# A change to a kernel

A Trainium2 kernel in Tile. Each change is traced through the code before it is run; then its result is given, and at the end why.

## The inputs

From the reference program:

~~~python
D_MODEL = 1024
BATCH = 1
SEQ = 256
DEPTH = 2
GRID_W = 64
CTX_LEN = 256
N_MIXERS = 4
GROUP_W = D_MODEL // N_MIXERS
HEAD_DIM = 64
N_HEADS = GROUP_W // HEAD_DIM
CONV_W = 4
CONV_PAD = (CONV_W // 2, CONV_W - 1 - CONV_W // 2)
LRU_C = 8.0
RWKV_LORA_W = 32
RWKV_LORA_A = 32
RWKV_LORA_G = 64
RWKV_GN_EPS = 64e-5
CHUNK = 64
D_FF = 2816
N_EXPERTS = 8
TOP_K = 2
D_FF_EXPERT = 1408
MOE_BLOCK = 256
N_DENSE = (DEPTH + 1) // 2
N_MOE = DEPTH // 2
EPS = 1e-6
A_COLS = 2 * GROUP_W
B_COLS = 3 * GROUP_W + 2 * RWKV_LORA_W + 2 * RWKV_LORA_A + RWKV_LORA_G
C_COLS = 4 * GROUP_W + 4 * N_HEADS
D_COLS = 4 * GROUP_W + 4 * N_HEADS
OFF_B = A_COLS
OFF_C = OFF_B + B_COLS
OFF_D = OFF_C + C_COLS
IN_COLS = OFF_D + D_COLS
kernel_name = 'hybrid_group_diffusion_trunk'
_first_inputs = setup_inputs
_narrow_inputs = setup_inputs
~~~

The reference program's inputs, by name, type and shape:

~~~text
x: float32 [1, 256, 1024]
c: float32 [1, 1024]
ctx: float32 [1, 256, 1024]
c_ctx: float32 [1024]
mod_w: float32 [2, 1024, 6144]
mod_b: float32 [2, 6144]
norm_mix_g: float32 [2, 1024]
norm_ffn_g: float32 [2, 1024]
w_in: float32 [2, 1024, 3552]
w_out: float32 [2, 1024, 1024]
lru_conv_w: float32 [2, 4, 256]
lru_conv_b: float32 [2, 256]
lru_w_a: float32 [2, 2, 4, 64, 64]
lru_b_a: float32 [2, 2, 256]
lru_w_x: float32 [2, 2, 4, 64, 64]
lru_b_x: float32 [2, 2, 256]
lru_lambda: float32 [2, 2, 256]
rwkv_mu: float32 [2, 2, 960]
rwkv_w_up: float32 [2, 2, 32, 256]
rwkv_w0: float32 [2, 2, 256]
rwkv_a_up: float32 [2, 2, 32, 256]
rwkv_a0: float32 [2, 2, 256]
rwkv_g_up: float32 [2, 64, 256]
rwkv_k_k: float32 [2, 256]
rwkv_k_a: float32 [2, 256]
rwkv_r_k: float32 [2, 256]
rwkv_ln_g: float32 [2, 256]
rwkv_ln_b: float32 [2, 256]
mlstm_i_b: float32 [2, 2, 4]
mlstm_f_b: float32 [2, 2, 4]
mlstm_norm_g: float32 [2, 256]
gdn_conv_w: float32 [2, 4, 768]
gdn_a_log: float32 [2, 2, 4]
gdn_dt_bias: float32 [2, 2, 4]
gdn_norm_g: float32 [2, 256]
ffn_w_gate: float32 [1, 1024, 2816]
ffn_w_up: float32 [1, 1024, 2816]
ffn_w_down: float32 [1, 2816, 1024]
moe_router: float32 [1, 1024, 8]
moe_w_gate: float32 [1, 8, 1024, 1408]
moe_w_up: float32 [1, 8, 1024, 1408]
moe_w_down: float32 [1, 8, 1408, 1024]
final_norm_g: float32 [1024]
~~~

## The kernel

This version passes the check below. Parts that the changes do not touch are left out, as marked.

~~~python
import math
from contextlib import ExitStack
import numpy as np
import concourse.bass as bass
import concourse.tile as tile
from concourse import mybir
from concourse._compat import with_exitstack
F32 = mybir.dt.float32
F32R = mybir.dt.float32r
BF = mybir.dt.bfloat16
I32 = mybir.dt.int32
AF = mybir.ActivationFunctionType
ALU = mybir.AluOpType
AX = mybir.AxisListType
PSUM = bass.MemoryType.PSUM
DRAM = bass.MemoryType.DRAM
P = 128
L = 2
D = 1024
T = 256
G = 256
H = 4
HD = 64
GRID = 64
ROWS = T // GRID
DFF = 2816
NE = 8
DFE = 1408
NFT = DFF // P
NFE = DFE // P
EPS = 1e-6
GN_EPS = 64e-5
HW_ = 0.5 * math.exp(-0.5)
NEG = -1e30
# ... lines 35 to 40 stand in the diff
    rng = lambda a, n: list(range(a, a + n))
    m += rng(OFF_B + 768, 128)
    misc = rng(OFF_B + 896, 64)
    for d in range(2):
        misc += rng(OFF_C + 1024 + (2 + d) * 4, 4)
        misc += rng(OFF_D + 1024 + d * 4, 4)
        misc += rng(OFF_D + 1024 + (2 + d) * 4, 4)
        misc += rng(OFF_C + 1024 + d * 4, 4)
        misc += [-1] * 16
    m += misc
    m += rng(OFF_B, 768)
    m += rng(OFF_D, 1024)
# ... lines 53 to 57 left out
NT_IN = 28
PVN = {}
# ... lines 60 to 69 left out
def _consts():
    cols, off = [], 0
    def add(name, a):
        nonlocal off
        a = np.asarray(a, np.float32).reshape(P, -1)
        CSTN[name] = (off, a.shape[1])
        cols.append(a)
        off += a.shape[1]
    p = np.arange(P)
    q = p % 64
    i = np.arange(64)
    add("ident", np.eye(P))
    add("id2", q[:, None] == i[None])
    add("bones", (p[:, None] // 64 == p[None, :] // 64))
    add("ind2", p[:, None] // 64 == np.arange(2)[None])
# ... lines 85 to 88 left out
    add("id16", np.arange(32)[None, None, :] == 2 * np.arange(16)[None, :, None] + ((p % 32) // 16)[:, None, None])
    t = np.arange(T)
# ... lines 91 to 120 left out
    add("one", np.full((P, 1), 1.0))
    add("half", np.full((P, 1), 0.5))
    return np.concatenate(cols, 1)
CST = _consts()
def _negmasks():
    p = np.arange(P)
    q, i = (p % 64)[:, None], np.arange(64)[None]
    pi, ii = p[:, None], p[None]
    g = np.where(np.stack([q <= i, q >= i], 1), 0.0, NEG)
    m = np.where(np.stack([pi <= ii, pi >= ii], 1), 0.0, NEG)
    return np.concatenate([g.reshape(P, -1), m.reshape(P, -1)], 1).astype(np.float32)
CSTM = _negmasks()
def cat(t, off, ap):
    b = t[:] if not isinstance(t, bass.AP) else t
    return bass.AP(tensor=b.tensor, offset=b.offset + off, ap=[list(b.ap[0])] + [list(a) for a in ap])
# ... lines 136 to 139 left out
def iter_chain(name, first, second):
    for _ in first:
        yield name + "0"
    for _ in second():
        yield name + "1"
class Trunk:
    def __init__(self, ctx, tc, t, dbg=None):
# ... lines 147 to 162 left out
        self.ident = self.k("ident")
        self.bones = self.k("bones")
        self.one = self.k("one")
        self.ind2 = self.k("ind2")
        self.identr = self.cp.tile([P, P], F32R, name="identr")
        nc.scalar.copy(self.identr, self.ident)
# ... lines 169 to 173 left out
    def ph(self, label):
        pass
    def nm(self, b):
        self.n += 1
        return f"{b}_{self.n}"
# ... lines 179 to 184 left out
    def ps(self, i=None, shape=(P, 512)):
        if i is None:
            i = self.turn1 = 1 - self.turn1
        return self.pm.tile(list(shape), F32, name=self.nm("pc"), tag=f"pc{i}", bufs=1)
    def ps2(self, i=None):
        if i is None:
            i = self.turn2 = 1 - self.turn2
        return self.pm.tile([P, 2, 512], F32, name=self.nm("pm"), tag=f"pm{i}", bufs=1)
    def pjt(self, n="pj"):
        return self.pj.tile([P, 512], F32, name=self.nm(n), tag="pj")
    turn1 = turn2 = 0
    def mm(self, out, lhsT, rhs, start=True, stop=True):
        self.nc.tensor.matmul(out, lhsT, rhs, start=start, stop=stop)
# ... lines 198 to 200 left out
    def wsplit(self, src, k, n, tag="w"):
        nc = self.nc
        w = self.w32p.tile([P, self.WMAX[0]], F32, name=self.nm("w"), tag="w32", bufs=self.WB[0])
        hi = self.wp.tile([P, self.WMAX[1]], F32R, name=self.nm("whi"), tag="whi", bufs=self.WB[1])
        lo = self.wp.tile([P, self.WMAX[1]], F32R, name=self.nm("wlo"), tag="wlo", bufs=self.WB[1])
        w, hi, lo = w[:, 0:k * n], hi[:, 0:k * n], lo[:, 0:k * n]
        nc.sync.dma_start(w.rearrange("p (k n) -> p k n", k=k), src)
        nc.scalar.copy(hi, w)
        nc.vector.tensor_sub(lo, w, hi.bitcast(F32))
        return hi.rearrange("p (k n) -> p k n", k=k), lo.rearrange("p (k n) -> p k n", k=k)
# ... lines 211 to 214 left out
    def mm3(self, out, wh, wl, xh, xl, first, last):
        self.mm(out, wh, xh, start=first, stop=False)
        self.mm(out, wh, xl, start=False, stop=False)
        self.mm(out, wl, xh, start=False, stop=last)
# ... lines 219 to 231 left out
    def mod_block(self, l, j, wide=False):
        self.ph(f'mod{l}')
        nc = self.nc
        ps = self.pjt()
        for k in range(8):
            n = 4 if wide else 2
            for q in range(4 // n):
                if wide:
                    w = self.wk.tile([P, 1024], F32, name=self.nm("mw"), tag="mw", bufs=16)
                else:
                    w = self.w32p.tile([P, self.WMAX[0]], F32, name=self.nm("mw"), tag="w32", bufs=self.WB[0])
# ... lines 243 to 249 left out
        sb = self.w32p.tile([P, self.WMAX[0]], F32, name=self.nm("msb"), tag="w32", bufs=self.WB[0])[:, 0:256]
        nc.vector.tensor_copy(sb, ps[:, 0:256])
        tp = self.pjt()
        for q in range(2):
            nc.tensor.transpose(tp[:, 128 * q:128 * q + 128], sb[:, 128 * q:128 * q + 128], self.ident)
        m = self.modt[l]
        out = cat(m, 8 * j * 2, [[2, 2], [4, 4], [1, 2]])
        src = cat(tp, 0, [[128, 2], [32, 4], [1, 2]])
        o, _ = PVN["modb"]
        b = cat(self.pvt[l], o + 8 * j, [[1, 2], [2, 4], [0, 2]])
        nc.vector.tensor_tensor(out, src, b, op=ALU.add)
# ... lines 261 to 266 left out
        ps = self.ps(side)
# ... lines 268 to 270 left out
    def rsqrt_tiny(self, src, n, scale, eps, side=0, wide=()):
        nc = self.nc
        x, y, w, xh = (self.sm((P, 16), f"rq{i}{side}", 1)[:, 0:n] for i in range(4))
        nc.vector.tensor_scalar(x, src, scale, eps, op0=ALU.mult, op1=ALU.add)
        nc.vector.tensor_scalar(xh, x, -0.5, None, op0=ALU.mult)
        nc.vector.tensor_scalar(y.bitcast(I32), x.bitcast(I32), 1, None, op0=ALU.logical_shift_right)
        nc.vector.tensor_scalar(y.bitcast(I32), y.bitcast(I32), -1, 0x5F3759DF, op0=ALU.mult, op1=ALU.add)
        for it in range(3):
            nc.vector.tensor_tensor(w, y, y, op=ALU.mult)
            nc.vector.tensor_tensor(w, w, xh, op=ALU.mult)
            if wide and it == 2:
                for i, o in enumerate(wide):
# ... lines 283 to 287 left out
    def parts(self, x, n):
        h, lo = self.sm((P, n), "pth", 2, F32R), self.sm((P, n), "ptl", 2, F32R)
# ... lines 290 to 292 left out
    def col_bcast(self, out, parts, j):
        for i, x in enumerate(parts):
            self.mm(out, cat(x, j, [[0, out.shape[0]]]), self.identr, i == 0, i == 1)
    def stat_add(self, k, lo):
        nc = self.nc
        x = self.xT[:, k, lo:512]
        if k == 0:
            self.nacc = self.wk.tile([P, 512], F32, name=self.nm("nacc"), tag="nacc", bufs=1)
            nc.scalar.activation(self.nacc[:, lo:512], x, AF.Square)
            return
        sq = self.wk.tile([P, 512], F32, name=self.nm("nsq"), tag="nsq", bufs=2)
        nc.scalar.activation(sq[:, lo:512], x, AF.Square)
        nc.vector.tensor_tensor(self.nacc[:, lo:512], self.nacc[:, lo:512], sq[:, lo:512], op=ALU.add)
    def rms_rows(self, lo):
        ps = self.ps()
        n = (512 - lo) // 128
        for b in range(n):
            self.mm(ps[:, b:b + 1], self.nacc[:, lo + 128 * b:lo + 128 * b + 128], self.one)
        rn = self.parts(self.rsqrt_tiny(ps[:, 0:n], n, 1.0 / D, EPS), n)
        ps = self.ps()
# ... lines 313 to 315 left out
    def norm(self, l, gname, isc, ish, lo, rs, h32=None):
# ... lines 317 to 319 left out
        for s in range(lo // 256, 2):
            gas[s] = self.sm((P, 8), "nga", 2)
            nc.vector.scalar_tensor_tensor(gas[s], self.modv(l, isc, s), 1.0, self.pv(l, gname, 0, 8),
                                           op0=ALU.add, op1=ALU.mult)
        for k in range(8):
            t = self.wk.tile([P, 512], F32, name=self.nm("nt"), tag="nt", bufs=3)
            nc.vector.tensor_tensor(t[:, lo:512], self.xT[:, k, lo:512], rs[:, lo:512], op=ALU.mult)
            for s in range(lo // 256, 2):
                o = t[:, 256 * s:256 * s + 256]
                ga, sh = gas[s][:, k:k + 1], self.modc(l, ish, s, k)
                if s == 0 and k % 2:
                    nc.vector.tensor_scalar(o, o, ga, sh, op0=ALU.mult, op1=ALU.add)
                else:
                    nc.scalar.activation(o if h32 is None else h32[:, k], o, AF.Identity, scale=ga, bias=sh)
            if h32 is None:
                nc.scalar.copy(self.hh[:, k, lo:512], t[:, lo:512])
                nc.vector.tensor_sub(self.hl[:, k, lo:512], t[:, lo:512], self.hh[:, k, lo:512].bitcast(F32))
    def inproj(self, l, tiles, evac, lat_only=()):
        if sorted(tiles[0:4]) == list(range(4)):
            pss = [self.pjt() for _ in range(2)] + [self.ps(), self.ps()]
            for k in range(8):
                wh, wl = self.wsplit(self.t["w_in0"][l, :, k], 4, P)
                for i in range(4):
                    tl, lo = tiles[i], 256 if i in lat_only else 0
                    self.mm3(pss[i][:, lo:512], wh[:, tl], wl[:, tl], self.hh[:, k, lo:512], self.hl[:, k, lo:512],
# ... lines 345 to 350 left out
        for i, tl in enumerate(tiles):
            if tl < 4:
                continue
            ps = self.pjt()
            lo = 256 if i in lat_only else 0
            for k in range(8):
                if k % 4 == 0:
                    wh, wl = self.wsplit(self.t["w_in"][l, tl - 4, :, k:k + 4], 4, P)
                self.mm3(ps[:, lo:512], wh[:, k % 4], wl[:, k % 4], self.hh[:, k, lo:512], self.hl[:, k, lo:512],
# ... lines 360 to 409 left out
        A.update(c0=c0, w0h=w0h, a0h=a0h, bah=bah, bxh=bxh, ka2=ka2, ka1=ka1, ngh=ngh, gnh=gnh, msb=msb,
                 csc=csc, sp2=sp2)
# ... lines 412 to 435 left out
        return self.wk.tile(list(shape), F32, name=self.nm(tag), tag=tag, bufs=1)
# ... lines 437 to 444 left out
    def cz(self, tag, bufs=2):
        return self.wk.tile([P, 2, 2, 64], F32, name=self.nm(tag), tag=tag, bufs=bufs)
    def sm(self, shape, tag, bufs, dt=F32):
        return self.sp.tile(list(shape), dt, name=self.nm(tag), tag=tag, bufs=bufs)
# ... lines 449 to 461 left out
    def head_sums(self, sq, ps, off=0):
# ... lines 463 to 483 left out
    def gates(self, s, src, carry, res):
# ... lines 485 to 545 left out
        tp = self.ps(1)
# ... lines 547 to 564 left out
        res.update(ro=rows[0], e4=rows[1], cg=cg, cm=cm, mfin=mfin)
        yield
    def inverse(self, lane, regs, qv, off):
# ... lines 568 to 590 left out
        pg = [v8(pgt[:, d]) for d in range(2)]
# ... lines 592 to 631 left out
    def rwkv(self, l, s, sh, state, skip, new):
# ... lines 633 to 648 left out
        ps = self.ps(0)
# ... lines 650 to 678 left out
        nc.vector.tensor_tensor(t8(Dp), t8(S), cat(S, 31, [[513, 2], [64, 8], [0, 64]]), op=ALU.subtract)
        Ep = a4("d")
        nc.scalar.activation(cat(Ep, 1, [[519, 2], [65, 8], [1, 64]]), t8(Dp), AF.Exp, scale=-HW_)
        nc.scalar.activation(cat(Ep, 0, [[584, 2], [65, 8]]), midc, AF.Exp, scale=HW_)
# ... lines 683 to 704 left out
        nc.vector.scalar_tensor_tensor(v2(be), v2(tha), 1.0, cat(kkn, 0, [[0, 2], [1, 512]]), op0=ALU.add, op1=ALU.mult)
# ... lines 706 to 737 left out
        of = b2("b").rearrange("p (d i b) -> p d i b", d=2, i=8)
# ... lines 739 to 754 left out
        for d in range(2):
            pg = self.ps2(0)
# ... lines 757 to 780 left out
        pp = self.ps2(0)
# ... lines 782 to 787 left out
        pp = self.ps2(0)
# ... lines 789 to 800 left out
        if skip:
            pg = self.ps(0)
# ... lines 803 to 810 left out
        else:
            RG = []
            for d in range(2):
                RG.append(a4("bf"[d]).rearrange("p (i a b) -> p i a b", i=8, a=2))
                pg = self.ps2(0)
# ... lines 816 to 833 left out
        for _ in inv:
            yield
        X = self.x64["r"]
# ... lines 837 to 846 left out
        sm = self.cz
# ... lines 848 to 894 left out
        ps = self.ps(0)
# ... lines 896 to 917 left out
        ps = self.ps(0)
        self.head_bcast(ps, rn[0])
        nc.vector.tensor_tensor(ysum, ysum, ps, op=ALU.mult)
# ... lines 921 to 926 left out
        nc.vector.tensor_tensor(v2(bon), v2(pb), sh(2), op=ALU.mult)
# ... lines 928 to 931 left out
    def gdn(self, l, s, u, gt, state, skip, new):
# ... lines 933 to 941 left out
        src = (1, 0)[:nq]
# ... lines 943 to 970 left out
        pg = self.ps2(1)
# ... lines 972 to 980 left out
        pd = self.ps2(1)
        dt = a4("c")
        col = lambda a, c, d, hp: cg[:, a, 4 * c + 2 * d + hp:4 * c + 2 * d + hp + 1]
# ... lines 984 to 992 left out
        at = t8(a4("d"))
        nc.vector.tensor_tensor(at, bd(ks[0]), t8(dt), op=ALU.mult)
# ... lines 995 to 1010 left out
        gate = None if skip else u(3)
# ... lines 1012 to 1050 left out
        for _ in inv:
            yield
        X = self.x64["g"]
# ... lines 1054 to 1056 left out
        sm = self.cz
# ... lines 1058 to 1106 left out
        nc.scalar.activation(v2(tg), gate, AF.Tanh, scale=0.5)
        nc.vector.scalar_tensor_tensor(v2(tg), v2(tg), 1.0, gate, op0=ALU.add, op1=ALU.mult)
# ... lines 1109 to 1113 left out
        ps = self.ps(1)
# ... lines 1115 to 1126 left out
    def yout(self, s, j, t):
# ... lines 1128 to 1132 left out
        hh, hl = self.hh[:, j:j + 2, sl], self.hl[:, j:j + 2, sl]
        self.nc.scalar.copy(hh, t)
        self.nc.vector.tensor_sub(hl, t, hh.bitcast(F32))
    def mlstm(self, l, s, p, gt, lane, state, skip, new):
# ... lines 1137 to 1140 left out
        PS = lambda: self.ps2(side)[:, 0]
# ... lines 1142 to 1150 left out
        for src, dst in ((k, kt), (v, v1[:, :, :, 0:64])):
            tp = PS()
# ... lines 1153 to 1171 left out
        S = f4(b2("e")) if lane == "r" else self.wk.tile([P, 2, 2, 66], F32, name=self.nm("ms"), tag="ms", bufs=1)
# ... lines 1173 to 1199 left out
        for par in range(2):
# ... lines 1201 to 1208 left out
            pd = self.ps2(side)
# ... lines 1210 to 1249 left out
        nc.vector.tensor_reduce(ss, v8(sq), axis=AX.X, op=ALU.add)
# ... lines 1251 to 1258 left out
        tp = PS()
# ... lines 1260 to 1271 left out
    def rglru(self, l, s, p, state, skip, new):
# ... lines 1273 to 1277 left out
        for d in range(2):
            pp = self.ps2(1)
# ... lines 1280 to 1295 left out
        nc.vector.scalar_tensor_tensor(v2(TI), v2(TI), 1.0, cat(u, 0, [[0, 2], [1, 512]]), op0=ALU.add, op1=ALU.mult)
# ... lines 1297 to 1308 left out
        hs = [self.r2(c) for c in ("mc", "md")]
        for d in range(2):
            hf = self.cp.tile([P, 2], F32, name=self.nm("lst"), tag=f"lst{d}", bufs=1) if s == 0 else None
            for j in range(2):
                c, o = slice(256 * j, 256 * j + 256), slice(512 * d + 256 * j, 512 * d + 256 * j + 256)
                rv = (lambda a: cat(a, T - 1, [[-1, T]])) if d else (lambda a: a)
                nc.vector.tensor_tensor_scan(rv(hs[d][:, c]), rv(TA[:, o]), rv(TI[:, o]),
                                             0.0 if s == 0 else state[d][:, j:j + 1], op0=ALU.mult, op1=ALU.add)
                if s == 0:
                    e = 256 * j + (0 if d else T - 1)
                    nc.vector.tensor_copy(hf[:, j:j + 1], hs[d][:, e:e + 1])
            new.append(hf)
        yield
        if not skip:
            g2 = self.r2("ma")
            g2v = v2(g2)
            gate = p(1)
            nc.scalar.activation(g2v, gate, AF.Square)
            nc.vector.tensor_scalar(g2, g2, 0.044715, 1.0, op0=ALU.mult, op1=ALU.add)
            nc.vector.tensor_tensor(g2v, g2v, gate, op=ALU.mult)
            nc.scalar.activation(g2, g2, AF.Tanh, scale=math.sqrt(2.0 / math.pi))
            nc.vector.scalar_tensor_tensor(g2v, g2v, 1.0, gate, op0=ALU.add, op1=ALU.mult)
            nc.vector.tensor_tensor(hs[0], hs[0], hs[1], op=ALU.add)
            nc.vector.scalar_tensor_tensor(g2v, g2v, 0.5, v2(hs[0]), op0=ALU.mult, op1=ALU.mult)
            self.yout(s, 0, g2v)
            yield
    def mixers(self, l, xsrc, xdst):
# ... lines 1336 to 1344 left out
        pd = self.dr.tile([P, NT_IN, 2 * T], F32, name=f"pd{l}")
        def pieces(lane, t0, s):
            have = {}
            def piece(i):
                if i not in have:
                    t = have[i] = self.wk.tile([P, 2, T], F32, name=self.nm("pp"), tag=f"pp{lane}", bufs=self.NPP[lane])
                    j, c = t0 + 2 * i, slice(256 * s, 256 * s + 256)
                    if j == 6:
                        nc.sync.dma_start(t[:, 0], pd[:, j, c])
                        if not (last and s == 0):
                            nc.sync.dma_start(t[0:64, 1], pd[0:64, j + 1, c])
                    else:
                        nc.sync.dma_start(t, pd[:, j:j + 2, c])
                return have[i]
            return piece
        def start(name, unit, t0, *a0):
            st = []
            def run(s, lane):
# ... lines 1363 to 1365 left out
                for _ in unit(l, s, pieces(lane, t0, s), *a0[s], *a, st if s else None, last and s == 0, [] if s else st):
                    yield f"{name}{l}{s}"
                if s:
                    self.left.discard(name)
            for s in range(2):
                lane = self.LATE[l] if s and name == "mlstm" else self.LANE[name]
                self.lanes[lane].append(run(s, lane))
        def project(name, t0, tiles, ev1, lat_only):
            def ev(i, ps):
# ... lines 1375 to 1388 left out
                nc.sync.dma_start(pd[r, t0 + j, lo:512], o[r, lo:512])
            yield from self.inproj(l, [self.WTILE[i] for i in tiles], ev,
                                   [i for i, t in enumerate(tiles) if t - t0 in lat_only and t - t0 != 7] if last else ())
# ... lines 1392 to 1410 left out
        def ev_ml(s, j, o, x):
            if s == 1:
                x, o = self.colmaj(x), o.rearrange("p (c r) -> p c r", r=ROWS)
            nc.scalar.mul(o, x, HD ** -0.5 if j in (2, 3) else 1.0)
# ... lines 1415 to 1419 left out
        def gates():
            raw = self.graw
            for _ in self.gates(0, raw[:, 0:256], None, gts[0]):
                yield f"gates{l}"
            for _ in self.gates(1, raw[:, 256:512], gts[0]["mfin"], gts[1]):
                yield f"gates{l}"
        def proj():
            units = dict(rwkv=(0, [7, 6, 0, 1, 2, 3, 4, 5], ev_rwkv, (0, 1, 7), self.rwkv, ((), ())),
                         gdn=(8, list(range(8, 16)), by_stream(ev_gdn), (0, 1, 6, 7), self.gdn, ((gts[0],), (gts[1],))),
                         mlstm=(16, list(range(16, 24)), by_stream(ev_ml), (0, 1, 6, 7), self.mlstm, ((gts[0],), (gts[1],))),
                         lru=(24, list(range(24, 28)), ev_lru, (2, 3), self.rglru, ((), ())))
            for name in self.ORDER[l]:
                t0, tiles, ev, skip, unit, args = units[name]
                yield from project(name, t0, tiles, ev, skip)
                if name == "rwkv":
                    self.lanes[self.LANE["gates"]].append(gates())
# ... lines 1436 to 1445 left out
        self.spilled, self.left, self.early = set(), {"lru", "rwkv", "mlstm", "gdn"}, []
        part, full = None, len(self.fill[l])
        while self.going or filling or any(self.lanes):
            if self.going:
                self.ph(f"inp{l}")
                self.going = next(pr, "end") != "end"
            pace = next((p for e, p in self.PACE[l] if n < e), self.PACE[l][-1][1])
            n += 1
            credit[3] += pace[3]
            while filling and credit[3] >= 1:
                self.ph(f"modx{l}")
                filling = next(md, "end") != "end"
                credit[3] -= 1
            if part is None and not self.going and len(self.fill[l]) < full - 1 and len(self.left) <= self.PART[l]:
                self.early = [k for i, m in enumerate(("lru", "rwkv", "gdn", "mlstm")) if m not in self.left for k in (2 * i, 2 * i + 1)]
                part = self.outproj_part(l, self.early, xsrc, xdst)
            if part is not None:
                self.ph(f"outp{l}")
                next(part, None)
            for i, q in enumerate(self.lanes):
                credit[i] = min(credit[i], 0) if not q else credit[i] + pace[i]
                while credit[i] >= 1:
                    credit[i] -= 1
                    while q:
                        self.ph(self.lab.get(id(q[0]), "mix"))
                        r = next(q[0], "end")
# ... lines 1472 to 1475 left out
        for _ in part or ():
            pass
# ... lines 1478 to 1486 left out
    WTILE = [T_RKV + i for i in range(6)] + [T_WA, T_MISC] + list(range(8, 28))
    def fetch_y(self, ks, lo):
        nc = self.nc
        for k in ks:
            for q in range(lo // 256, 2):
                if (k - k % 2, q) in self.spilled:
# ... lines 1493 to 1495 left out
                    nc.scalar.copy(self.hh[:, k, sl], t)
                    nc.vector.tensor_sub(self.hl[:, k, sl], t, self.hh[:, k, sl].bitcast(F32))
    def outproj_sum(self, l, m, ks, lo):
        ps = self.pjt()
        i = 0
        while i < len(ks):
            n = next(n for n in (4, 2) if ks[i:i + n] == list(range(ks[i], ks[i] + n)))
            wh, wl = self.wsplit(self.t["w_out"][l, m, :, ks[i]:ks[i] + n], n, P)
            for q in range(n):
                k = ks[i + q]
                self.mm3(ps[:, lo:512], wh[:, q], wl[:, q], self.hh[:, k, lo:512], self.hl[:, k, lo:512],
# ... lines 1507 to 1509 left out
    def outproj_part(self, l, ks, src, dst):
# ... lines 1511 to 1514 left out
        for m in range(8):
            x = self.st2()
            nc.sync.dma_start(x[:, lo:512], src[:, m, lo:512])
# ... lines 1518 to 1533 left out
    def ffn(self, l):
# ... lines 1535 to 1538 left out
        for g in range(NFT // 2):
            if g % 2 == 0:
                pg = [self.ps(), self.ps()] + [self.pjt("pf") for _ in range(2)]
            else:
                pg = [p[:, i] for p in (self.ps2(), self.ps2()) for i in range(2)]
            for k in range(8):
                wh, wl = self.wsplit(self.t["ffn_gu"][g, :, k], 4, P)
                for i in range(4):
                    self.mm3(pg[i], wh[:, i], wl[:, i], self.hh[:, k], self.hl[:, k], k == 0, k == 7)
            for i in range(2):
                f = 2 * g + i
                a = self.wk.tile([P, 512], F32, name=self.nm("fg"), tag="fg", bufs=2)
                nc.scalar.activation(a, pg[2 * i], AF.Silu)
                nc.vector.tensor_tensor(a, a, pg[2 * i + 1], op=ALU.mult)
                nc.scalar.copy(fh[:, f], a)
                nc.vector.tensor_sub(fl[:, f], a, fh[:, f].bitcast(F32))
        for m in range(8):
            ps = self.pjt()
            for f0 in range(0, NFT, 4):
                n = min(4, NFT - f0)
                wh, wl = self.wsplit(self.t["ffn_d"][0, m, :, f0:f0 + n], n, P)
                for k in range(n):
                    f = f0 + k
                    self.mm3(ps, wh[:, k], wl[:, k], fh[:, f], fl[:, f], f == 0, f == NFT - 1)
            self.resid(l, 5, self.xT[:, m], m, ps, 0)
            self.stat_add(m, 0)
    def moe_route(self, h32):
        self.ph('route')
        nc = self.nc
        mp = self.mp
        self.ones_ = cat(self.one, 0, [[0, P]])
        one = lambda n, sh, dt=F32: mp.tile(list(sh), dt, name=n, tag=n, bufs=1)
        mc, ro = self.mcst, self.router
        mk = lambda n: mc[:, MCN[n][0]:MCN[n][0] + MCN[n][1]]
        self.mk = mk
# ... lines 1574 to 1576 left out
        lt = one("lgt", (8, 256))
        nc.vector.tensor_copy(lt, pl[0:8, 0:256])
        pt = self.ps()
        for b in range(2):
            self.mm(pt[:, 8 * b:8 * b + 8], lt[:, 128 * b:128 * b + 128], self.ident[0:8, 0:8])
        lg = one("lg", (P, 2, 8))
        nc.vector.tensor_copy(lg, pt[:, 0:16].rearrange("p (b e) -> p b e", b=2))
        mx = one("mx", (P, 2, 8))
        for b in range(2):
            nc.vector.max(mx[:, b], lg[:, b])
        gt, eq = one("cgt", (P, 2, 8, 8)), one("ceq", (P, 2, 8, 8))
        oth = lg.unsqueeze(2).to_broadcast([P, 2, 8, 8])
        own = lg.unsqueeze(3).to_broadcast([P, 2, 8, 8])
        nc.vector.tensor_tensor(gt, oth, own, op=ALU.is_gt)
        nc.vector.tensor_tensor(eq, oth, own, op=ALU.is_equal)
        tri = mk("tri8").rearrange("p (a b) -> p a b", a=8).unsqueeze(1).to_broadcast([P, 2, 8, 8])
        nc.vector.tensor_tensor(eq, eq, tri, op=ALU.mult)
        nc.vector.tensor_tensor(gt, gt, eq, op=ALU.add)
        rank = one("rank", (P, 2, 8))
        nc.vector.tensor_reduce(rank, gt, axis=AX.X, op=ALU.add)
        s1, s2 = one("s1", (P, 2, 8)), one("s2", (P, 2, 8))
        nc.vector.tensor_scalar(s1, rank, 0.0, None, op0=ALU.is_equal)
        nc.vector.tensor_scalar(s2, rank, 1.0, None, op0=ALU.is_equal)
        w = one("gw", (P, 2, 2))
        nc.vector.tensor_tensor(w[:, :, 1:2], mx[:, :, 1:2], mx[:, :, 0:1], op=ALU.subtract)
        nc.scalar.activation(w[:, :, 1:2], w[:, :, 1:2], AF.Exp)
        nc.vector.tensor_scalar(w[:, :, 0:1], w[:, :, 1:2], 1.0, None, op0=ALU.add)
        nc.vector.reciprocal(w[:, :, 0:1], w[:, :, 0:1])
        nc.vector.tensor_tensor(w[:, :, 1:2], w[:, :, 1:2], w[:, :, 0:1], op=ALU.mult)
        gate, sm = one("gate", (P, 2, 8)), one("selm", (P, 2, 8))
        self.gate = gate
        nc.vector.tensor_tensor(sm, s1, s2, op=ALU.add)
        for b in range(2):
            nc.vector.tensor_scalar(s1[:, b], s1[:, b], w[:, b, 0:1], None, op0=ALU.mult)
            nc.vector.scalar_tensor_tensor(gate[:, b], s2[:, b], w[:, b, 1:2], s1[:, b], op0=ALU.mult, op1=ALU.add)
        pp = self.ps()
# ... lines 1613 to 1629 stand in the diff
                tp = self.ps()
                for k in range(4):
                    nc.tensor.transpose(tp[:, 128 * k:128 * k + 128], h32[:, 4 * q + k, 128 * b:128 * b + 128], self.ident)
                o = slice(512 * q, 512 * q + 512)
# ... lines 1634 to 1667 stand in the diff
                oht[e] = T_("oht", (P, 256), 4, F32R)
                ps = self.ps()
                for b in range(2):
                    nc.tensor.transpose(ps[:, 128 * b:128 * b + 128], oh[:, b, i].bitcast(F32), self.ident)
# ... lines 1672 to 1687 stand in the diff
            tp = self.ps()
            for k in range(n):
                nc.tensor.transpose(tp[:, 128 * k:128 * k + 128], hs[:, 128 * k:128 * k + 128], self.ident)
            v = tp[:, 0:128 * n].rearrange("p (a b) -> p a b", a=n)
# ... lines 1692 to 1702 stand in the diff
                n = 4 if c < 2 else 3
                pg = self.ps2()
                for j in range(2):
# ... lines 1706 to 1712 stand in the diff
                        turn(*late, hth, htl)
                hs = T_("hs", (P, 512), 2)[:, 0:128 * n]
                nc.scalar.activation(hs, pg[:, 0, 0:128 * n], AF.Silu)
                nc.vector.tensor_tensor(hs, hs, pg[:, 1, 0:128 * n], op=ALU.mult)
# ... lines 1717 to 1729 stand in the diff
                        turn(*late, hth, htl)
                        late = None
                    next(more, None)
                    if k0 == 0:
# ... lines 1734 to 1741 stand in the diff
    def final(self):
        nc = self.nc
        self.ph("final")
        fg = self.cp.tile([P, 8], F32, name="fing")
        nc.sync.dma_start(fg, self.t["fin_g"])
        for k in range(8):
            self.stat_add(k, 256)
        rs = self.rms_rows(256)
        y = self.wk.tile([P, 8, 256], F32, name="fy")
        for k in range(8):
            nc.vector.scalar_tensor_tensor(y[:, k], self.xT[:, k, 256:512], fg[:, k:k + 1], rs[:, 256:512],
                                           op0=ALU.mult, op1=ALU.mult)
            if k % 2:
                nc.sync.dma_start(self.t["out"][:, k - 1:k + 1], y[:, k - 1:k + 1])
    WMAX, WB = (512, 512), (3, 2)
    def scope(self, **names):
        es = ExitStack()
        for k, b in names.items():
            setattr(self, k, es.enter_context(self.tc.tile_pool(name=self.nm(k), bufs=b,
                                                                side="right" if k in ("xp", "w32p") else "left")))
        return es
    def run(self, stop=None):
# ... lines 1764 to 1767 left out
        self.hh = hp.tile([P, 8, 512], F32R, name="hh")
        self.hl = hp.tile([P, 8, 512], F32R, name="hl")
        wps = self.scope(wp=1)
        self.w32p = self.wp
        self.identb = self.cp.tile([P, P], BF, name="identb")
        nc.vector.tensor_copy(self.identb, self.ident)
        self.gmaskb = self.cp.tile([P, 2, 64], BF, name="gmaskb")
        self.mmaskb = self.cp.tile([P, 2, 128], BF, name="mmaskb")
        xs = self.scope(xp=1)
# ... lines 1777 to 1783 left out
        for j in range(2):
            for _ in self.mod_block(0, j, True):
                pass
# ... lines 1787 to 1793 left out
        xs.close()
        xsrc = self.t["x_t"]
        for l in range(L):
# ... lines 1797 to 1803 left out
            if stop == ("y", l):
# ... lines 1805 to 1809 left out
                for q, r in ((0, 0), (1, 1), (2, 2), (3, 3), (4, 6), (5, 7), (6, 4), (7, 5)):
                    nc.vector.tensor_add(t[:, r, o:512], self.hh[:, q, o:512].bitcast(F32), self.hl[:, q, o:512].bitcast(F32))
# ... lines 1812 to 1816 left out
            xs = self.scope(xp=1)
            lo = 0 if l < L - 1 else 256
            self.xT = self.xp.tile([P, 8, 512 - lo], F32, name=f"xT{l + 1}")
            if lo:
                self.xT = cat(self.xT, -lo, [[512 - lo, 8], [1, 512]])
                h32 = self.xp.tile([P, 8, 256], F32, name="h32")
                ws = self.scope(w32p=1)
                big = self.w32p
                self.mcst = big.tile([P, MCST.shape[1]], F32, name="mcst")
                nc.sync.dma_start(self.mcst, self.t["mcst"])
                self.router = big.tile([P, 8, 8], F32, name="router")
                nc.sync.dma_start(self.router, self.t["router"])
                self.w32p = self.wp
# ... lines 1830 to 1834 left out
            if l < L - 1:
# ... lines 1836 to 1839 left out
                if stop == ("x", l):
                    nc.sync.dma_start(self.t["out"], self.xT)
                    es.close()
                    xs.close()
                    wps.close()
                    hold.close()
                    return
                rs = self.rms_rows(0)
                self.norm(l + 1, "nmg", 1, 0, 0, rs)
                es.close()
                xs.close()
        self.norm(L - 1, "nfg", 4, 3, 256, rs, h32)
        es.close()
        wps.close()
        mps = self.scope(mp=1)
        es = self.scope(wk=1)
        self.moe_route(h32)
# ... lines 1857 to 1866 stand in the diff
        self.final()
        es.close()
        ws.close()
        xs.close()
        hold.close()
MCN = {}
def _mconsts():
# ... lines 1874 to 1879 stand in the diff
        off += a.shape[1]
        cols.append(a)
    return np.concatenate(cols, 1)
MCST = _mconsts()
def _layout(i):
    f = lambda n: np.asarray(i[n], np.float32)
    tl = lambda a: a.reshape(-1, P).T
    o = {}
    x = np.stack([f("ctx")[0], f("x")[0]])
    o["x_t"] = x.transpose(2, 0, 1).reshape(8, P, 512).transpose(1, 0, 2)
    cv = np.stack([f("c_ctx"), f("c")[0]], -1)
# ... lines 1891 to 1940 left out
    for d in range(2):
        for g, n in enumerate(("lru_w_a", "lru_w_x")):
# ... lines 1943 to 1956 left out
    mg = mg.reshape(NE, 2, 2, 4, P, DFE)
    o["moe_gu"] = mg[..., 0:1024].reshape(NE, 2, 2, 4, P, 2, 512).transpose(0, 5, 1, 2, 4, 3, 6)
    o["moe_gv"] = mg[..., 1024:].transpose(0, 1, 2, 4, 3, 5)
    o["moe_d"] = f("moe_w_down")[0].reshape(NE, NFE, P, 2, 512).transpose(0, 3, 2, 1, 4)
# ... lines 1961 to 1981 left out
~~~

## The check

Each version is built for the chip and then run in the instruction-level simulator with its race detector on. The run must end, and the outputs must be finite and agree with the reference within bounds. A version can fail by a data race, a semaphore race, a deadlock, NaN or inf, wrong values, a read of memory that it has not written, or a refusal by the build. The simulator fills memory that was never written with NaN and refuses most reads of bytes that still belong to an earlier tile. Tile gives a tile its slot at its first write; tiles of one tag take their slots in the order in which the code first writes them, while other ready work may be reordered; a deadlock over slots is found when the kernel is built.

## Change 1, to the kernel above

~~~diff
--- before.py
+++ after.py
@@ -35,6 +35,8 @@
 OFF_B = 512
 OFF_C = OFF_B + 960
 OFF_D = OFF_C + 1040
+FULL = 5
+SLOTS = ((0, 1), (2, 5), (3, 6), (4, 7))
 SCRATCH = 1024
 def _colmap():
     m = []
@@ -1613,17 +1615,37 @@
         self.mm(pp[:, 0:8], mk("ustrict"), sm[:, 0])
         self.mm(pp[:, 8:16], mk("ustrict"), sm[:, 1], True, False)
         self.mm(pp[:, 8:16], self.ones_, sm[:, 0], False, True)
-        pos = one("pos", (P, 2, 8))
-        nc.vector.tensor_copy(pos, pp[:, 0:16].rearrange("p (b e) -> p b e", b=2))
-        self.pos, self.selm = pos, sm
         pc = self.ps()
         self.mm(pc[:, 0:8], self.ones_, sm[:, 0], True, False)
         self.mm(pc[:, 0:8], self.ones_, sm[:, 1], False, True)
-        big = one("big", (P, 1))
-        nc.vector.tensor_reduce(big, pc[:, 0:8], axis=AX.X, op=ALU.max)
-        bigi = one("bigi", (P, 1), mybir.dt.int32)
+        nat, slot = one("nat", (P, 4, 8)), one("slot", (P, 4, 8))
+        slotg = one("slotg", (P, 2, 8))
+        nc.vector.tensor_copy(nat[:, 2], pc[:, 0:8])
+        nc.vector.tensor_copy(nat[:, 3], mk("iota")[:, 0:8])
+        nc.vector.scalar_tensor_tensor(nat[:, 0:2], pp[:, 0:16].rearrange("p (b e) -> p b e", b=2), 1.0, sm,
+                                       op0=ALU.add, op1=ALU.mult)
+        cd = one("cd", (P, 8))
+        nc.vector.scalar_tensor_tensor(cd, nat[:, 2], 8.0, nat[:, 3], op0=ALU.mult, op1=ALU.subtract)
+        c7, m7 = one("c7", (P, 7, 7)), one("m7", (P, 7, 7))
+        nc.vector.tensor_tensor(c7, cat(cd, 1, [[0, 7], [1, 7]]), cat(cd, 1, [[1, 7], [0, 7]]), op=ALU.is_gt)
+        crank = one("crank", (P, 7))
+        nc.vector.tensor_reduce(crank, c7, axis=AX.X, op=ALU.add)
+        nc.vector.tensor_tensor(m7, cat(crank, 0, [[0, 7], [1, 7]]), cat(nat, 24, [[1, 7], [0, 7]]), op=ALU.is_equal)
+        def by_slot(out, x, n):
+            w7 = one("w7", (P, 4, 7, 7))[:, 0:n]
+            nc.vector.tensor_tensor(w7, cat(x, 1, [[8, n], [0, 7], [1, 7]]), cat(m7, 0, [[0, n], [7, 7], [1, 7]]), op=ALU.mult)
+            nc.vector.tensor_reduce(out[:, :, 1:8], w7, axis=AX.X, op=ALU.add)
+            nc.vector.tensor_copy(out[:, :, 0:1], x[:, :, 0:1])
+        by_slot(slot, nat, 4)
+        sid = one("sid", (P, 8), I32)
+        nc.vector.tensor_copy(sid, slot[:, 3])
+        by_slot(slotg, gate, 2)
+        over, big, bigi = one("over", (P, 8)), one("big", (P, 1)), one("bigi", (P, 1), I32)
+        nc.vector.tensor_tensor(over, slot[:, 2], mk("room"), op=ALU.subtract)
+        nc.vector.tensor_reduce(big, over, axis=AX.X, op=ALU.max)
+        nc.vector.tensor_scalar(big, big, 0.0, None, op0=ALU.max)
         nc.vector.tensor_copy(bigi, big)
-        self.big = bigi
+        self.nat, self.slot, self.slotg, self.sid, self.crank, self.big = nat, slot, slotg, sid, crank, bigi
         th, tl = (cat(self.hl, 2048 * i, [[1024, 2], [1, 1024]]) for i in range(2))
         for b in range(2):
             for q in range(2):
@@ -1634,34 +1656,68 @@
                 nc.scalar.copy(th[:, b, o], tp)
                 nc.vector.tensor_sub(tl[:, b, o], tp, th[:, b, o].bitcast(F32))
         self.tokh, self.tokl = th, tl
-    def moe_block(self, off):
+    def moe_rest(self):
+        nc = self.nc
+        one = lambda n, sh: self.mp.tile(list(sh), F32, name=n, tag=n, bufs=1)
+        left, room = one("slot", (P, 4, 8))[:, 0:2], one("cd", (P, 8))
+        nc.vector.memset(room[:, 0:1], 128.0)
+        nc.vector.tensor_scalar(room[:, 1:8], self.crank, float(FULL - 1), 64.0, op0=ALU.is_lt, op1=ALU.mult)
+        nc.vector.tensor_scalar(room[:, 1:8], room[:, 1:8], 64.0, None, op0=ALU.add)
+        nc.vector.tensor_tensor(left, self.nat[:, 0:2], cat(room, 0, [[0, 2], [1, 8]]), op=ALU.subtract)
+        for off in (0, 128):
+            self.moe_block(list(range(NE)), [False] * NE, left, self.gate, off)
+    def moe_main(self):
+        ids = [0]
+        for s in range(1, NE):
+            ids.append(self.nc.values_load(self.sid[0:1, s:s + 1], engines=[mybir.EngineType.SP], min_val=0, max_val=NE - 1))
+        order = [s for p in SLOTS for s in p]
+        self.moe_block([ids[s] for s in order], [s >= FULL for s in order],
+                       *([t[:, 0:2, s] for s in order] for t in (self.slot, self.slotg)), 0)
+    def moe_block(self, ids, small, place, gate, off):
         self.ph(f"moe{off}")
         nc = self.nc
         mp = self.mp
         T_ = lambda n, sh, bufs, dt=F32: mp.tile(list(sh), dt, name=self.nm(n), tag=n, bufs=bufs)
-        iota = self.mk("iota")
+        col = lambda t, b, e: t[e][:, b:b + 1] if isinstance(t, list) else t[:, b, e:e + 1]
+        iota, iota2 = self.mk("iota1"), self.mk("iota2")
         if off:
             io = T_("ceq", (P, 128), 1)
             nc.vector.tensor_scalar(io, iota, float(off), None, op0=ALU.add)
             iota = io
         gs, oht, ys = {}, {}, {}
+        def weights(name, e, *i):
+            e = ids[e]
+            t = self.t[name]
+            if isinstance(e, int):
+                return t[(e,) + i]
+            return t[(bass.ds(e, 1),) + i].rearrange("a p k n -> (a p) k n")
         def gather(p):
+            half = small[2 * p + 1]
             oh = T_("oh", (P, 2, 2, 128), 1, F32R)
             for b in range(2):
                 for i in range(2):
                     e = 2 * p + i
-                    nc.vector.tensor_scalar(oh[:, b, i], iota, self.pos[:, b, e:e + 1], self.selm[:, b, e:e + 1],
-                                            op0=ALU.is_equal, op1=ALU.mult)
+                    nc.vector.tensor_scalar(oh[:, b, i], iota2 if small[e] else iota, col(place, b, e), None, op0=ALU.is_equal)
             xh, xl = T_("xgh", (P, 8, 256), 1, F32R), T_("xgl", (P, 8, 256), 1, F32R)
-            x[:] = xh, xl
+            xs = T_("xgs", (P, 8, 64), 1) if half else None
+            x[:] = xh, xl, xs
+            n = 192 if half else 256
             for k in range(8):
                 ps = self.ps()
-                for i, tk in enumerate((self.tokh, self.tokl)):
+                ohc = lambda b, o, n: cat(oh, 256 * b + o, [[1, n]])
+                tk = lambda i, b: (self.tokh, self.tokl)[i][:, b, 128 * k:128 * k + 128]
+                for b in range(2):
+                    self.mm(ps[:, 0:n], tk(0, b), ohc(b, 0, n), b == 0, b == 1 and not half)
+                if half:
                     for b in range(2):
-                        self.mm(ps[:, 256 * i:256 * i + 256], tk[:, b, 128 * k:128 * k + 128],
-                                oh[:, b].rearrange("p a c -> p (a c)"), b == 0, b == 1)
-                nc.scalar.copy(xh[:, k], ps[:, 0:256])
-                nc.scalar.copy(xl[:, k], ps[:, 256:512])
+                        self.mm(ps[:, 128:192], tk(1, b), ohc(b, 128, 64), False, b == 1)
+                m = 128 if half else 256
+                for b in range(2):
+                    self.mm(ps[:, 256:256 + m], tk(1, b), ohc(b, 0, m), b == 0, b == 1)
+                nc.scalar.copy(xh[:, k, 0:m], ps[:, 0:m])
+                nc.scalar.copy(xl[:, k, 0:m], ps[:, 256:256 + m])
+                if half:
+                    nc.vector.tensor_copy(xs[:, k], ps[:, 128:192])
                 yield
             for i in range(2):
                 e = 2 * p + i
@@ -1672,16 +1728,20 @@
                 nc.scalar.copy(oht[e], ps[:, 0:256])
                 ps = self.ps()
                 for b in range(2):
-                    self.mm(ps[:, 0:1], oh[:, b, i].bitcast(F32), self.gate[:, b, e:e + 1], b == 0, b == 1)
+                    self.mm(ps[:, 0:1], oh[:, b, i].bitcast(F32), col(gate, b, e), b == 0, b == 1)
                 gs[e] = T_("gs", (P, 1), 4)
                 nc.vector.tensor_copy(gs[e], ps[:, 0:1])
         def back(p):
             for m in range(8):
                 ps = self.ps()
-                for i in range(2):
+                n = 0
+                for i in ((0, 1), (1, 0))[m % 2]:
+                    e = 2 * p + i
+                    r = slice(64 * (m // 4), 64 * (m // 4) + 64) if small[e] else slice(0, P)
+                    c = 128 * (m % 4 if small[e] else m)
                     for q in range(2):
-                        self.mm(ps[:, 0:256], ys[2 * p + i][q][:, 128 * m:128 * m + 128], oht[2 * p + i],
-                                i + q == 0, i + q == 2)
+                        self.mm(ps[:, 0:256], ys[e][q][r, c:c + 128], oht[e][r], n == 0, n == 3)
+                        n += 1
                 nc.vector.scalar_tensor_tensor(self.xT[:, m, 256:512], ps[:, 0:256], self.modc(L - 1, 5, 1, m),
                                                self.xT[:, m, 256:512], op0=ALU.mult, op1=ALU.add)
         def turn(c, n, hs, hth, htl):
@@ -1692,11 +1752,8 @@
             h = slice(4 * c, 4 * c + n)
             nc.scalar.copy(hth[:, h], v)
             nc.vector.tensor_sub(htl[:, h], v, hth[:, h].bitcast(F32))
-        x = []
-        for _ in gather(0):
-            pass
-        for e in range(NE):
-            xh, xl = (t[:, :, 128 * (e % 2):128 * (e % 2) + 128] for t in x)
+        def large(e, more):
+            xh, xl = (t[:, :, 128 * (e % 2):128 * (e % 2) + 128] for t in x[0:2])
             hth, htl = T_("hth", (P, NFE, 128), 1, F32R), T_("htl", (P, NFE, 128), 1, F32R)
             late = None
             for c in range(3):
@@ -1706,7 +1763,7 @@
                     o = pg[:, j, 0:128 * n]
                     for k in range(8):
                         if k % 4 == 0:
-                            w = self.t["moe_gu"][e, c, j, k // 4] if c < 2 else self.t["moe_gv"][e, j, k // 4]
+                            w = weights("moe_gu", e, c, j, k // 4) if c < 2 else weights("moe_gv", e, j, k // 4)
                             wh, wl = self.wsplit(w, 4, 128 * n)
                         self.mm3(o, xh[:, k], xl[:, k], wh[:, k % 4], wl[:, k % 4], k == 0, k == 7)
                     if late and j == 0:
@@ -1717,13 +1774,10 @@
                 late = (c, n, hs)
                 if c == 1 and e % 2 == 0 and e:
                     back(e // 2 - 1)
-            more = gather(e // 2 + 1) if e % 2 and e < NE - 1 else iter(())
-            yh, yl = (cat(self.hh, 2048 * (e % 2) + 1024 * q, [[1, 1024]]) for q in range(2))
-            ys[e] = yh, yl
             po = [self.pjt("pd") for _ in range(2)]
             for k0, n in ((0, 4), (4, 4), (8, 3)):
                 for c in range(2):
-                    wh, wl = self.wsplit(self.t["moe_d"][e, c, :, k0:k0 + n], n, 512)
+                    wh, wl = self.wsplit(weights("moe_d", e, c, slice(0, P), slice(k0, k0 + n)), n, 512)
                     for k in range(n):
                         self.mm3(po[c], hth[:, k0 + k], htl[:, k0 + k], wh[:, k], wl[:, k], k0 + k == 0, k0 + k == NFE - 1)
                     if late:
@@ -1734,8 +1788,67 @@
                         next(more, None)
             for c in range(2):
                 oc, o = slice(512 * c, 512 * c + 512), po[c]
-                nc.scalar.mul(yh[:, oc], o, gs[e])
-                nc.vector.scalar_tensor_tensor(yl[:, oc], o, gs[e], yh[:, oc].bitcast(F32), op0=ALU.mult, op1=ALU.subtract)
+                nc.scalar.mul(ys[e][0][:, oc], o, gs[e])
+                nc.vector.scalar_tensor_tensor(ys[e][1][:, oc], o, gs[e], ys[e][0][:, oc].bitcast(F32), op0=ALU.mult, op1=ALU.subtract)
+        def chunk(src, k, n):
+            w = self.w32p.tile([P, self.WMAX[0]], F32, name=self.nm("w"), tag="w32", bufs=self.WB[0])
+            w = w[:, 0:k * n].rearrange("p (k n) -> p k n", k=k)
+            nc.sync.dma_start(w, src)
+            return w
+        def little(e, more):
+            xs = x[2]
+            H_ = [slice(0, 64), slice(64, 128)]
+            ht = T_("hts", (P, NFE, 64), 1)
+            def gated(pg, n):
+                hs = T_("hs", (P, 512), 2)[:, 0:n]
+                nc.scalar.activation(hs, pg[:, 0, 0:n], AF.Silu)
+                nc.vector.tensor_tensor(hs, hs, pg[:, 1, 0:n], op=ALU.mult)
+                return hs
+            pg = self.ps2()
+            for j in range(2):
+                for kq in range(2):
+                    w = [chunk(weights("moe_gu", e, c, j, kq), 4, 512) for c in range(2)]
+                    for k in range(4):
+                        for h in range(2):
+                            self.mm(pg[H_[h], j], xs[:, 4 * kq + k], w[h][:, k], kq + k == 0, kq == 1 and k == 3)
+            hs0 = gated(pg, 512)
+            pg = self.ps2()
+            for j in range(2):
+                for kq in range(2):
+                    w = chunk(weights("moe_gv", e, j, kq), 4, 384)
+                    for k in range(4):
+                        for h in range(2):
+                            self.mm(pg[H_[h], j, 0:192], xs[:, 4 * kq + k], w[:, k, 192 * h:192 * h + 192], kq + k == 0,
+                                    kq == 1 and k == 3)
+                if j == 0:
+                    tp = self.ps()
+                    for k in range(4):
+                        nc.tensor.transpose(tp[:, 128 * k:128 * k + 128], hs0[:, 128 * k:128 * k + 128], self.ident)
+                    nc.scalar.copy(ht[:, 0:8].rearrange("p (h k) t -> p h k t", h=2),
+                                   tp.rearrange("p (k h t) -> p h k t", k=4, h=2))
+            hs1 = gated(pg, 192)
+            po = self.pjt("pd")
+            for k0, n in ((0, 4), (4, 4), (8, 3)):
+                w = [chunk(weights("moe_d", e, c, slice(0, P), slice(k0, k0 + n)), n, 512) for c in range(2)]
+                for k in range(n):
+                    for h in range(2):
+                        self.mm(po[H_[h]], ht[:, k0 + k], w[h][:, k], k0 + k == 0, k0 + k == NFE - 1)
+                if k0 == 0:
+                    tp = self.ps()
+                    for k, h, r, a, m in ((0, 0, 0, 0, 128), (1, 0, 0, 128, 64), (1, 1, 64, 0, 64), (2, 1, 0, 64, 128)):
+                        self.mm(tp[r:r + m, 64 * k:64 * k + 64], hs1[:, a:a + m], self.ident[:, H_[h]])
+                    nc.scalar.copy(ht[:, 8:11], tp[:, 0:192].rearrange("p (k t) -> p k t", k=3))
+                for _ in range(3):
+                    next(more, None)
+            nc.scalar.mul(ys[e][0][:, 0:512], po, gs[e])
+            nc.vector.scalar_tensor_tensor(ys[e][1][:, 0:512], po, gs[e], ys[e][0][:, 0:512].bitcast(F32), op0=ALU.mult, op1=ALU.subtract)
+        x = []
+        for _ in gather(0):
+            pass
+        for e in range(NE):
+            more = gather(e // 2 + 1) if e % 2 and e < NE - 1 else iter(())
+            ys[e] = [cat(self.hh, 2048 * (e % 2) + 1024 * q, [[1, 1024]]) for q in range(2)]
+            (little if small[e] else large)(e, more)
             for _ in more:
                 pass
         back(NE // 2 - 1)
@@ -1857,10 +1970,10 @@
         es.close()
         self.w32p, self.wp, self.WMAX, self.WB = big, self.mp, (2048, 2048), (6, 3)
         es = self.scope(wk=1)
-        self.moe_block(0)
+        self.moe_main()
         big = nc.values_load(self.big[0:1, 0:1], min_val=0, max_val=256)
-        with tc.If(big > 128):
-            self.moe_block(128)
+        with tc.If(big > 0):
+            self.moe_rest()
         es.close()
         mps.close()
         es = self.scope(wk=1)
@@ -1874,6 +1987,8 @@
     cols, off = [], 0
     p = np.arange(P)
     for name, a in (("ustrict", p[:, None] < p[None]), ("iota", np.repeat(p[None], P, 0)),
+                    ("iota1", np.repeat(p[None] + 1, P, 0)), ("iota2", np.repeat(p[None] % 64 + 1, P, 0)),
+                    ("room", np.repeat(np.where(np.arange(NE) < FULL, 128, 64)[None], P, 0)),
                     ("tri8", np.repeat((np.arange(8)[None] < np.arange(8)[:, None]).reshape(1, 64), P, 0))):
         a = np.asarray(a, np.float32)
         MCN[name] = (off, a.shape[1])
~~~

### Trace

1. Hunks in order.
- Constants `FULL = 5`, `SLOTS`.
- `moe_route`: `pos`/`selm` replaced by `nat`, `slot` (P,4,8), `slotg`, `cd`, `c7`, `m7`, `crank`, `w7`, `sid`, `over`; `big` is recomputed.
- `moe_rest` (new tiles of tags `slot` and `cd`), `moe_main` (`values_load` of `sid`), new `moe_block` arguments.
- `gather`: `xgs`, PSUM columns 0:192, 128:192, 256:384.
- Gate matmul through `col`; `back` gets row slices, a swapped order and `stop` at `n == 3`.
- `large` wraps the old body; `weights` uses `bass.ds`.
- New `chunk` (tag `w32`, 6 slots) and `little` (`hts`, `hs`, `ps2`, `pj`, `ps`).
- `run`: `tc.If(big > 0)`. `_mconsts`: `iota1`, `iota2`, `room`.

2. Are the routing tables written before they are read? `nat[:, 2]` is the counts, `nat[:, 3]` is 0..7, and `nat[:, 0:2]` is (pos+1)·sm, so unselected tokens hold 0 and never match `iota1` (1..128). `cd` = 8·count − e is distinct per expert: equal values need e−e' to be a multiple of 8. `c7[a][b]` = cd[1+b] > cd[1+a], so `crank` is a permutation of 0..6. `cat(nat, 24, ...)` reads `nat[:, 3]`, so `m7[s][e]` = (crank[e] == s). `by_slot` writes columns 1:8 by reduce and 0:1 by copy, which covers `slot` and `slotg`. Expert 0 stays in slot 0; `sid[s]` is the expert of rank s−1.

3. Does overflow handling agree? `room` by slot is 128 for slots 0..4 and 64 for 5..7. In `moe_rest`, `crank < 4` gives 64+64 = 128 (slots 1..4), otherwise 64. `left` = place − room; pass `off=0` matches 1..128 and `off=128` matches 129..256. A small expert with 256 tokens leaves 1..192, which is covered. Tokens already served get `left` ≤ 0. The new `slot` and `cd` tiles follow old tiles whose readers are all before the `If`; `left` reads `nat` and `room`, not the old `slot`.

4. Pairing: `order` = 0,1,2,5,3,6,4,7 gives `small` = F,F,F,T,F,T,F,T. Small experts are always odd, so `half = small[2*p+1]` fits. `col` on lists gives `t[e][:, b:b+1]` of a (P,2) view, a legal pointer scalar. `iota2` duplicates the one-hot in columns 64..127, so `oht[e]` rows and `gs[e]` rows 64..127 repeat rows 0..63.

5. Does the second `start` in `gather` spoil a group? The Trainium skill, PSUM, states that a first matmul clears the written bits of the whole bank and keeps the data. With `half`: group A writes 0:192 (start at b=0), then `tk(1, b)` adds onto 128:192 with `False` while those bits are set, giving hi+lo. Only then `ps[:, 256:384]` starts; the earlier columns are finished and only read. `xh[:, k, 0:128]`, `xl[:, k, 0:128]` are written and `large` for even e reads exactly 0:128. `xs` is read by `little` only. Whether a continuation on part of a group's columns is accepted is not printed.

6. Gate/up in `little`: `pg[H_[h], j]` is partitions 0:64 or 64:128 of bank j. The two groups lie in quadrants 0–1 and 2–3, which are independent, and each starts at `kq + k == 0`. Both contract over 128 partitions, so they are column tiles, which may share a bank. `w32`: two chunks live per step against 6 slots, each freed by its matmuls.

7. Layout of `ht`. `hs0[h·64+t, 128k+x]` is feature 512h+128k+x; the transpose gives columns (k,h,t) and the copy places them at tile 4h+k, which is correct. For `hs1`, half h holds features 1024+192h+a. Tile 8: h0 a 0:128. Tile 9 rows 0:64: h0 a 128:192; rows 64:128: h1 a 0:64. Tile 10: h1 a 64:192. `self.ident[:, H_[h]]` selects the token half. Each matmul is start and stop in its own columns or quadrants, so `tp[:, 0:192]` is fully written. `ht[:, 8:11]` is written at `k0 == 0` and first read at `k0 == 8`.

8. Output of `little`: `po[h·64+t]` holds model columns 512h..512h+511; `ys[e][q][:, 0:512]` takes it. In `back`, m=0..3 uses rows 0:64 with c=128m, m=4..7 rows 64:128 with c=128(m−4). The values map correctly, and lhsT and rhs share a start partition.

9. Slots and order of `ys`. `back(e//2−1)` is traced in `large(e)` at c=1, before `ys[e]` is overwritten at the end of `large(e)`; `ys[e-1]` is overwritten in step e+1. `oht`/`gs` have 4 slots: `gather(p+1)` finishes in e=2p+1, after `back(p−1)` in e=2p. `xgs` has one slot: `gather(p+1)` writes it in the down phase, after the last `xs` read in the `moe_gv` loop. `pj`: `little` takes one tile where `large` takes two. No cycle appears.

10. Do the matmuls of one `back` group come from different row tiles? For pair p=1 (e=2 large, e=3 small), all four write `ps[:, 0:256]`, 128 partitions of one bank.
- m=0: two matmuls over partitions 0:128, then two over 0:64.
- m=1: two over 0:64, then two over 0:128.
- m=4: two over 0:128, then two over 64:128, row position 64.
- m=5: two over 64:128 (the first with start), then two over 0:128.
The Trainium skill, PSUM, warns that row tiles may not write one bank at once, and that software must order them; the measured collision is between different row tiles of one tiling mode. Here the two modes differ, and a 128-row matmul occupies the rows the 64-row one uses, so the two are not disjoint tiles.

11. Can the 0:64 and 64:128 tiles meet in one bank? Within one m only one half appears. Across m, `self.ps()` alternates `pc0`/`pc1`: m=3 (rows 0:64) and m=4 (rows 64:128) use different banks. m=2 and m=4 share a tag, but m=4's tile gets the slot after m=2's vector read. With the swap, small matmuls are adjacent across m=0→1, 2→3, 4→5, 6→7, each on the same half and in different banks. The Trainium skill does not say how a full-array matmul and a 64-row one to the same bank are ordered beyond matmuls completing in program order; a residual conflict remains possible.

12. Operands and space. `sid` is read on SP only, and the weight DMAs run on `nc.sync`. `xs`, `w`, `ht` are all F32; `ys`, `oht` both F32R. `moe_d[ds(e,1), c, 0:P, k0:k0+n]` is 4-D and fits the rearrange. New space per partition: `xgs` 2048 B, `hts` 2816 B, tables about 1.7 KiB, `mcst` 1056 B; the total cannot be formed. Plain fp32 matmuls with an output at partition 64 and M=64 touch only their own quadrants by the zero-region rule.

13. Weighing. No fault is certain on the printed lines. Possible ones, in the order met: a build refusal for space, or a refusal of the partial continuation of step 5, then a bank conflict in `back`. The riskiest new access is `self.mm(ps[:, 0:256], ys[e][q][r, c:c + 128], oht[e][r], ...)`; one half per m and a fresh `ps = self.ps()` per m keep disjoint row tiles in separate tiles. The forecast is a pass.

Verdict before the run: it passes the check (chance of passing: 66 in 100).

### Result

The version passed the check.

## Why change 1 passed

A near version failed with a data race:

~~~text
PsumBankConflict: PSUM bank conflict (core 0): PE WRITE(pc_2722_15407) and the earlier PE WRITE(pc_2722_15407) both use PSUM bank 2, partitions 0-31, and nothing orders them: the earlier instruction is PE instruction #7875 and engine PE is only synchronized with PE instructions through #7872. PSUM collision: two Tensor Engine matmuls from different row tiles (stationary operands at SBUF partitions 0 and 64, tiling mode 64x128) write the same PSUM bank quadrant (partitions 0-127 and 0-127) without ordering. The PE array runs different row tiles of one tiling mode concurrently; on trn2 this is NRT error 1004 (PSUM_COLLISION) at 4 or more fp32 columns per matmul and silently wrong sums at 1-2 c [cut]
~~~

From that version to this one:

~~~diff
--- before.py
+++ after.py
@@ -1836,7 +1836,6 @@
                 if k0 == 0:
                     tp = self.ps()
-                    for i, (h, a, n2, r) in enumerate(((0, 0, 128, 0), (0, 128, 64, 0), (1, 0, 64, 64), (1, 64, 128, 0))):
-                        o = 64 * (0, 1, 1, 2)[i]
-                        self.mm(tp[r:r + n2, o:o + 64], hs1[H_[h], a:a + n2], self.ident[H_[h], H_[h]])
+                    for k, h, r, a, m in ((0, 0, 0, 0, 128), (1, 0, 0, 128, 64), (1, 1, 64, 0, 64), (2, 1, 0, 64, 128)):
+                        self.mm(tp[r:r + m, 64 * k:64 * k + 64], hs1[:, a:a + m], self.ident[:, H_[h]])
                     nc.scalar.copy(ht[:, 8:11], tp[:, 0:192].rearrange("p (k t) -> p k t", k=3))
                 for _ in range(3):
~~~

The tightest place was the turn of `hs1` into `ht[:, 8:11]` in `little`: four matmuls write one `tp = self.ps()` tile, one PSUM bank.

The near version read `hs1[H_[h], a:a + n2]` against `self.ident[H_[h], H_[h]]`, so the operands started at partition 0 for h=0 and at 64 for h=1, each contracting over 64 rows. The message names two matmuls of tiling mode 64x128, stationary operands at partitions 0 and 64, both writing partitions 0-127 of bank 2. These are `(0, 0, 128, 0)` and `(1, 64, 128, 0)`, the only entries with 128 output partitions. Their columns, 0:64 and 128:192, are disjoint, which does not help.

The rule comes from the message and from the Trainium skill, PSUM: different row tiles of one tiling mode run concurrently and must not write one bank quadrant unordered.

The passing line, `self.mm(tp[r:r + m, 64 * k:64 * k + 64], hs1[:, a:a + m], self.ident[:, H_[h]])`, contracts over all 128 partitions from partition 0; the identity columns select the token half, so no second row tile exists. In `back`, one half per `m` and a fresh `self.ps()` keep rows 0:64 and 64:128 apart. On a chip: not run.

The trace in hindsight. Steps 10 and 11 applied the deciding rule to `back`, and step 6 to the gate/up matmuls of `little`; no step applied it to the `hs1` matmuls. Step 7 checked the layout of the four `hs1` matmuls and noted "its own columns or quadrants"; own columns are no protection against a row-tile conflict, and the protection here is the 128-row contraction of `hs1[:, a:a + m]`, which it did not name. Step 13 therefore ranked `back` as riskiest and passed over the place where the near version broke.

The result settles, for the build and simulator only: space fits (step 12), the continuation onto `ps[:, 128:192]` is accepted (step 5), and mixed 128-row and 64-row matmuls in `back` raise no conflict (step 11). Step 2 leaned on `tri8`-based `sm` and `cat`, both printed.

To carry over. When a change adds several matmuls into one PSUM tile, list each one's operand start partition and contraction rows: two of the same tiling mode that start at different partitions (0 and 64) and write a shared bank quadrant unordered collide even on disjoint columns. Selecting the half with identity columns over a 128-row contraction leaves a single row tile.
